# A change to a kernel

A Trainium2 kernel in raw Bass. Each change is traced through the code before it is run; then its result is given, and at the end why.

## The inputs

From the reference program:

~~~python
D_MODEL = 1024
BATCH = 1
SEQ = 1024
DEPTH = 2
N_META = 16
HEAD_DIM = 64
RWKV_HEADS = 8
RWKV_WIDTH = RWKV_HEADS * HEAD_DIM
DECAY_LORA = 64
ICLR_LORA = 64
GATE_LORA = 160
GN_EPS = 64e-5
MLA_HEADS = 8
QK_NOPE_DIM = 64
QK_ROPE_DIM = 32
V_HEAD_DIM = 64
Q_LORA_RANK = 256
KV_LORA_RANK = 256
ROPE_THETA = 10000.0
ATTN_BLOCK = 128
MLA_WIDTH = MLA_HEADS * V_HEAD_DIM
D_FF = 2816
CONV_WIDTH = 3
N_BRANCHES = 2
RWKV_COLS = 3 * RWKV_WIDTH + DECAY_LORA + ICLR_LORA + GATE_LORA
MLA_COLS = Q_LORA_RANK + KV_LORA_RANK + QK_ROPE_DIM
GATE_COLS = N_BRANCHES * D_MODEL
IN_COLS = RWKV_COLS + MLA_COLS + GATE_COLS
DEEPNORM_ALPHA = float((2 * DEPTH) ** 0.25)
DEEPNORM_BETA = float((8 * DEPTH) ** -0.25)
LN_EPS = 1e-5
RMS_EPS = 1e-6
kernel_name = "hybrid_rwkv7_mla_convffn_deepnorm"
~~~

The reference program's inputs, by name, type and shape:

~~~text
x: float32 [1, 1024, 1024]
meta_tokens: float32 [16, 1024]
ln_in_g: float32 [1024]
ln_in_b: float32 [1024]
w_in: float32 [2, 1024, 4416]
mu_shift: float32 [2, 1824]
w0: float32 [2, 512]
w_lora_up: float32 [2, 64, 512]
a0: float32 [2, 512]
a_lora_up: float32 [2, 64, 512]
g_lora_up: float32 [2, 160, 512]
k_k: float32 [2, 512]
k_a: float32 [2, 512]
r_k: float32 [2, 8, 64]
lnx_g: float32 [2, 512]
lnx_b: float32 [2, 512]
q_norm_g: float32 [2, 256]
w_uq: float32 [2, 256, 768]
kv_norm_g: float32 [2, 256]
w_uk: float32 [2, 256, 512]
w_uv: float32 [2, 256, 512]
w_proj_rwkv: float32 [2, 512, 1024]
w_proj_mla: float32 [2, 512, 1024]
w_out: float32 [2, 1024, 1024]
ln1_g: float32 [2, 1024]
ln1_b: float32 [2, 1024]
w_up: float32 [2, 1024, 5632]
conv_w: float32 [2, 3, 5632]
conv_b: float32 [2, 5632]
w_down: float32 [2, 2816, 1024]
ln2_g: float32 [2, 1024]
ln2_b: float32 [2, 1024]
~~~

## The kernel

This version passes the check below. Parts that the changes do not touch are left out, as marked.

~~~python
import itertools
import math
from contextlib import ExitStack
import concourse.bass as bass
from concourse import mybir
F32 = mybir.dt.float32
F32R = mybir.dt.float32r
ACT = mybir.ActivationFunctionType
ALU = mybir.AluOpType
AX = mybir.AxisListType
P = 128
DM = 1024
SEQ = 1024
META = 16
T = SEQ + META
DEPTH = 2
KD = DM // P
NB = 3
NW = 348
TP = NB * NW
# ... lines 21 to 23 left out
BLK = 128
NKB = (T + BLK - 1) // BLK
QG = ((0, 384), (384, 768), (768, T))
NG = len(QG)
# ... lines 28 to 33 stand in the diff
DECAY_LORA, ICLR_LORA, GATE_LORA = 64, 64, 160
# ... lines 35 to 38 left out
NOPE, ROPE = 64, 32
QK = NOPE + ROPE
# ... lines 41 to 43 left out
FF = 2816
# ... lines 45 to 47 left out
KF = FT // 2
MF = KD // 2
# ... lines 50 to 61 left out
def rows_of(b):
    return min(BLK, T - b * BLK)
def blocks_in(G):
    return range(QG[G][0] // BLK, (QG[G][1] + BLK - 1) // BLK)
# ... lines 66 to 68 left out
    def __init__(self, sem, credit=0, step=1):
        self.sem, self.credit, self.step = sem, credit, step
    def of(self, n):
        return n * self.step + self.credit * self.step
# ... lines 73 to 76 left out
        self.sem, self.names, self.per, self.at = sem, list(names), len(names), 0
# ... lines 78 to 80 left out
    def did(self, ins, name):
        assert self.names[self.at] == name, (self.names[self.at], name)
        self.at = (self.at + 1) % self.per
        ins.then_inc(self.sem, 1)
    def of(self, i, name, back=0):
        value = i * self.per + (1 - back) * self.per + self.names.index(name) + 1
        assert not isinstance(value, int) or value > 0, (i, name, back)
        return value
# ... lines 89 to 97 left out
        self.block = self.block_cm.__enter__()
# ... lines 99 to 105 left out
def build(nc, a, out):
    ds = bass.ds
    cursor = [0]
    def place(name, shape, dt, at):
        n = 4
        for s in shape[1:]:
            n *= s
        t = nc.alloc_sbuf_tensor_at(name, shape, dt, offset=at)
        cursor[0] = at + (n + 31) // 32 * 32
        return t
    def after(name, shape, dt=F32):
        return place(name, shape, dt, cursor[0])
    cursor[0] = 16512
    h_hi = after("h_hi", [P, KD, TP], F32R)
    low_tiles_at = cursor[0]
    h_lo = after("h_lo", [P, KD, TP], F32R)
    w_at = cursor[0]
    w_raw = [after(f"w_raw{i}", [P, 1024]) for i in range(2)]
    w_hi, w_lo = [], []
# ... lines 125 to 134 left out
    consts = after("consts", [P, 5])
# ... lines 136 to 138 left out
    psum = nc.alloc_psum_tensor("psum", [P, 8, 512], F32)
    pset = [psum[:, 0:NB, 0:NW], psum[:, NB:2 * NB, 0:NW]]
    def dram(name, shape):
        return nc.dram_tensor(name, shape, F32, kind="Internal").ap()
# ... lines 143 to 145 left out
    ymla_d = dram("ymla_scratch", [RT, P, TP])
# ... lines 147 to 163 left out
    def product(bank, kt, lhs_hi, lhs_lo, rhs_hi, rhs_lo, ready=None):
        last = None
        for k in range(kt):
            if ready is not None:
                ready(k)
            passes = ((lhs_hi, rhs_hi), (lhs_hi, rhs_lo), (lhs_lo, rhs_hi))
            for q, (w, x) in enumerate(passes):
                for n in range(NB):
                    last = nc.tensor.matmul(bank[:, n, :], w(k), x(k)[:, nrange(n)],
                                            start=(k == 0 and q == 0),
                                            stop=(k == kt - 1 and q == 2))
        return last
# ... lines 176 to 188 left out
    def keep_warm(bank, n):
        for _ in range(n):
            nc.tensor.matmul(psum[0:CH, bank, 0:4 * CH], ident[0:CH, 0:CH], pair_mask[:, :], start=True, stop=True)
    def product32(bank, pairs):
        last = None
# ... lines 194 to 209 left out
    def split_next(pool, u, hi_done, lo_done, width=1024):
        nc.gpsimd.tensor_tensor(w_hi[u][:, 0:width], w_raw[u][:, 0:width], consts[:, 4:5].broadcast_to([P, width]), ALU.mult).then_inc(hi_done, 1)
        pool.wait_ge(hi_done, u + 1)
        nc.gpsimd.tensor_tensor(w_lo[u][:, 0:width], w_raw[u][:, 0:width], w_hi[u][:, 0:width], ALU.subtract).then_inc(lo_done, 1)
        pool.wait_ge(lo_done, u + 1)
    def stream(s5):
        loaded0, loaded1, hi_done, split, used = s5
# ... lines 217 to 219 left out
    def wtile(slot, kt, w=P, off=0):
        return lambda k: slot[:, k * w + off:k * w + off + P]
# ... lines 222 to 224 left out
    def hk(t):
        return lambda k: t[:, k, :]
# ... lines 227 to 232 left out
        raw = w_raw[0][:, :].rearrange("p (k n) -> p k n", k=KD)
        return [(raw[:, :, c:c + n], w[:, :, at:at + n]) for c, n, at in mix]
    cursor[0] = base + 4 * (TP + 1) + 12
# ... lines 236 to 243 left out
    inv = after("inv", [P, 2 * KD])
# ... lines 245 to 271 left out
    with Phase(nc, "const_loaded", "inv_loaded", "act_steps", "dve_steps", "pool_steps", "pe_tr", "pe_rows", "rows_loaded", "first0_in", "first1_in", "ident_in", "first_up", "diag_zero", "diag_in",
# ... lines 273 to 277 left out
        acts, dves, pools = Steps(act_s, act_names), Steps(dve_s, dve_names), Steps(pool_s, pool_names)
# ... lines 279 to 341 left out
                    dves.did(nc.vector.tensor_copy(inv[:, :], psum[:, 7, 0:2 * KD]), "inv")
# ... lines 343 to 372 left out
            act.wait_ge(dves.sem, dves.of(0, "inv"))
# ... lines 374 to 378 left out
            act.wait_ge(acts.sem, acts.of(0, "inv"))
# ... lines 380 to 418 left out
        def _(pe):
# ... lines 420 to 433 left out
            def first(n, k):
# ... lines 435 to 445 left out
                        pe.wait_ge(dves.sem, dves.of(0, "inv"))
# ... lines 447 to 481 left out
    y_landed = [landing("y_landed", l, 0) for l in range(DEPTH)]
    rkv_landed = [landing("rkv_landed", l, 1) for l in range(DEPTH)]
    gate_landed = [landing("gate_landed", l, 2) for l in range(DEPTH)]
    def layer(l):
        w_in_v = a["w_in"][l].rearrange("(k p) n -> p k n", p=P)
        vecs = vecs_of[l]
        cursor[0] = base
# ... lines 489 to 508 left out
                 ("kn", 0), ("kn", 1), ("kn", 2), ("kn", 3)]
# ... lines 510 to 530 stand in the diff
        dve_names = ["gd1pad", "n0", "n1", "ra", "rb", "rr", "n2", "n3"]
# ... lines 532 to 538 stand in the diff
            u_acts = Steps(sm[11], [f"cp{n}" for n in copied] + [f"v{c}" for c in range(0, NC, 2)])
# ... lines 540 to 545 stand in the diff
                sp.wait_ge(tri_zero, 1)
# ... lines 547 to 571 left out
                def head_rows(m, n):
                    kind, i = tiles[n]
# ... lines 574 to 585 left out
                for c in range(NC):
                    who = u_acts if c % 2 == 0 else u_dves
# ... lines 588 to 597 left out
                for s in range(2):
                    sp.wait_ge(stored_a[s], 32 * len(copied) // 2)
# ... lines 600 to 612 stand in the diff
                    if u >= 3:
                        pe.wait_ge(split, u - 2)
                    product(pset[t % 2], KD, wtile(w_hi3[u % 3], KD), wtile(w_lo3[u % 3], KD), hk(h_hi), hk(h_lo)).then_inc(used, 1)
# ... lines 616 to 632 left out
                for n, (kind, i) in enumerate(tiles):
# ... lines 634 to 640 left out
                    if n >= 2:
                        kb, ib = tiles[n - 2]
# ... lines 643 to 648 left out
                for c in range(NC):
                    if c >= 2:
                        who = u_acts if c % 2 == 0 else u_dves
                        pe.wait_ge(who.sem, who.of(0, f"v{c - 2}"))
                    for k in range(LT):
# ... lines 654 to 660 stand in the diff
                def latent_tile(n, u, t, slot):
                    act.wait_ge(used, u + 1)
# ... lines 663 to 693 left out
                for c in range(0, NC, 2):
                    act.wait_ge(up_tile, len(tiles) + c + 1)
# ... lines 696 to 704 stand in the diff
                nc.vector.memset(tri[:, :], 0.0).then_inc(tri_zero, 1)
# ... lines 706 to 732 left out
                dve.wait_ge(tri_in, 16 * 6)
                nc.vector.tensor_scalar(mask_row, tri[:, 0:BLK], -BIG, None, ALU.mult).then_inc(early_done, 1)
# ... lines 735 to 758 stand in the diff
        row_bytes = (4 * TP + 31) // 32 * 32
# ... lines 760 to 768 stand in the diff
        PS = NS // RT
# ... lines 770 to 779 left out
        def rows_in(G):
            return [(b, e, x) for b in blocks_in(G) for e in range(2) for x in range(len(row_parts(b)))]
# ... lines 782 to 820 stand in the diff
                act_n += [f"hi{g + 1}_{HALF_AT[s][0]}{HALF_AT[s][1]}_{h}" for h in range(2)]
            for x, b, e, part in rows:
                dve_n += [max_names(x, b, e)[part]] + ([f"mx{x}_{b}_{e}"] if part else [])
# ... lines 824 to 831 stand in the diff
                if steps[n][2] or steps[n][1] == 0:
                    pool_n.append(f"add{n}")
# ... lines 834 to 857 stand in the diff
                return 4 + ring_no[x] % 2
            def ring_taken(x):
# ... lines 860 to 866 stand in the diff
                return 6 + group_no(n) % 2
            @block.sync
            def _(sp):
# ... lines 870 to 877 left out
                def load_values(g):
                    if g >= 2:
                        sp.wait_ge(pes.sem, pes.of(0, f"O{PS * (g - 1) - 1}"))
                    cols = slice(g * P, (g + 1) * P)
                    full = (NKB - 1) * BLK
                    sp.dma_start(vh[g % 2][:, 0:NKB - 1, :], v_rows[0:full, cols].rearrange("(b p) d -> p b d", p=BLK)).then_inc(v_in[g % 2], 16)
# ... lines 884 to 891 stand in the diff
                for u in range(2):
                    sp.dma_start(kview(KD)(w_raw[u]), w_in_v[:, :, 3 * RW + u * P:3 * RW + (u + 1) * P]).then_inc(next_in, 16)
                for g in range(RT):
# ... lines 895 to 898 left out
                    if g + 2 < RT:
# ... lines 900 to 921 stand in the diff
                        pool.wait_ge(pes.sem, pes.of(0, "RS{}_{}".format(*divmod(gi - 2, NG))))
                    if n and not (c == 1 and G):
                        pool.wait_ge(pools.sem, pools.of(0, f"add{n - 1}"))
# ... lines 925 to 944 stand in the diff
                        pools.did(nc.gpsimd.tensor_tensor(k_lo[p][1][:, :], k_raw[p][1][:, :], k_hi[p][1][0:QK, :], ALU.subtract), f"lo{g + 1}_k1")
            @block.tensor
            def _(pe):
                pes.give(pe)
                mm = nc.tensor.matmul
                def rows_of_scores(g, b, e, part):
                    m = row_no[g, b, e, part]
                    rows, (lo, hi) = rows_of(b), row_parts(b)[part]
                    if g and b == 0:
                        for x in "kq":
                            pe.wait_ge(acts.sem, acts.of(0, f"hi{g}_{x}{e}_1"))
                    if m >= 2:
                        pe.wait_ge(dves.sem, dves.of(0, row_taken(m - 2)))
                    q = q_hi[g % 2][e][0:QK, b * BLK:b * BLK + rows]
                    for at in range(lo, hi, 512):
                        end = min(at + 512, hi)
                        last = mm(row_view(m, at - lo, end - lo, rows), q, k_hi[g % 2][e][0:QK, at:end], start=True, stop=True)
                    if hi == b * BLK + rows:
# ... lines 963 to 977 stand in the diff
                    x, p = ("S", n, e), g % 2
                    if ring_taken(x):
                        pe.wait_ge(acts.sem, acts.of(0, ring_taken(x)))
                    if c == 0:
                        pe.wait_ge(acts.sem, acts.of(0, f"mc{g}_{G}_{e}"))
                    if n == PS and e == 0:
# ... lines 984 to 995 stand in the diff
                        last = mm(psum[0:kb, ring_bank(x), 0:kb], ident_r[0:kb, 0:kb], mask_col[0:kb, 0:kb], start=False, stop=True, skip_group_check=True)
                    pes.did(last, f"S{n}_{e}")
                def outputs(n):
                    g, G, c = steps[n]
                    q0, w, off, kb = cut(n)
                    if n % PS == 0:
                        pe.wait_ge(v_in[g % 2], 32 * (g // 2 + 1))
                    if c == 0 and group_no(n) >= 2:
                        pe.wait_ge(dves.sem, dves.of(0, "y{}_{}".format(*divmod(group_no(n) - 2, NG))))
# ... lines 1005 to 1011 stand in the diff
                    x = ("RS", g, G)
                    gi, w = NG * g + G, QG[G][1] - QG[G][0]
                    pe.wait_ge(acts.sem, acts.of(0, ring_taken(x)))
                    pe.wait_ge(pools.sem, pools.of(0, f"add{g * PS + END_OF[G]}"))
# ... lines 1016 to 1024 stand in the diff
# ... lines 1025 to 1028 left out
                    for x in shifts_at(n):
# ... lines 1030 to 1061 stand in the diff
                    for e in range(2):
# ... lines 1063 to 1067 left out
                    if s in HALF_AT and g + 1 < RT:
# ... lines 1069 to 1072 left out
                        for h in range(2):
                            cols = slice(h * TP // 2, (h + 1) * TP // 2)
                            acts.did(nc.scalar.activation(dst[p][e][0:QK, cols], src[p][e][:, cols], ACT.Copy), f"hi{g + 1}_{x}{e}_{h}")
# ... lines 1076 to 1093 stand in the diff
                    if g:
                        dve.wait_ge(acts.sem, acts.of(0, f"hi{g}_{x}{e}_1"))
# ... lines 1096 to 1114 stand in the diff
                        maximum(*r)
# ... lines 1116 to 1120 left out
        cursor[0] = rwkv_base
# ... lines 1122 to 1128 left out
        cursor[0] = rwkv_base
# ... lines 1130 to 1146 left out
        with Phase(nc, "raw0_loaded", "raw1_loaded", "hi_done", "split", "used", "act_pre", "dve_pre",
# ... lines 1148 to 1150 left out
            loaded, hi_done, split, used = stream(sm[0:5])
# ... lines 1152 to 1154 left out
            next_in = sm[10]
# ... lines 1156 to 1158 left out
            sums = Steps(sm[21], [f"{n}{k}" for k in range(KF) for n in ("s1_", "s3_", "s2_", "s4_")])
            w_dn = a["w_down"][l]
            @block.sync
            def _(sp):
# ... lines 1163 to 1174 left out
                for u in range(nt):
# ... lines 1176 to 1178 left out
                    elif u >= 2:
                        wsum_store(u - 2)
# ... lines 1181 to 1187 stand in the diff
                sp.wait_ge(outs[0].sem, outs[0].of(RT + 1))
# ... lines 1189 to 1221 left out
            def _(pe):
# ... lines 1223 to 1229 stand in the diff
                        pe.wait_ge(apre.sem, apre.of(0, ("raw_a", "raw_b")[s]))
# ... lines 1231 to 1286 left out
        cursor[0] = gate_end
        gst = [after(f"gst{i}", [P, TP]) for i in range(2)]
        rest_at = cursor[0]
        cursor[0] = rwkv_base
# ... lines 1291 to 1295 left out
        cursor[0] = rest_at
# ... lines 1297 to 1316 left out
        pe_n, act_n, dve_n = [], ["sq0"], []
# ... lines 1318 to 1363 left out
                def blocks_in(j):
                    if j:
                        sp.wait_ge(dves.sem, dves.of(0, f"I{j - 1}_t"))
                    sp.wait_ge(adg_out.sem, adg_out.of(j + 1))
                    sp.dma_start(blk[:, :, :], adg_d[j].rearrange("b u s i -> (b u) s i")).then_inc(blk_in.sem, 16)
# ... lines 1369 to 1617 left out
        cursor[0] = rwkv_base
        cursor[0] = chunks_end
# ... lines 1620 to 1624 left out
        cursor[0] = w_at
# ... lines 1626 to 1638 left out
        pe_n, act_n, dve_n = [], [], []
# ... lines 1640 to 1765 left out
                def outputs(c):
                    a_, t_ = am[c % 3], tokc[c % 2]
                    for j in range(RT):
                        for e in range(2):
                            dst = psum[e * HD:(e + 1) * HD, B_S1, j * CH:(j + 1) * CH]
                            mm(dst, t_[:, j, e * HD:(e + 1) * HD], a_[:, 2 * j + e, 3 * CH:4 * CH], start=False, stop=False, skip_group_check=True)
                        for e in range(2):
                            dst = psum[e * HD:(e + 1) * HD, B_S1, j * CH:(j + 1) * CH]
                            last = mm(dst, un[:, 2 * j + e, :], a_[:, 2 * j + e, CH:2 * CH], start=False, stop=True, skip_group_check=True)
                    pes.did(last, f"O{c}")
# ... lines 1776 to 1908 left out
        cursor[0] = rwkv_base + (4 * RT * TP + 31) // 32 * 32
# ... lines 1910 to 1935 left out
        early_hi = place("early_hi", [P, 1024], F32R, low_row[0] + 32)
        early_lo = place("early_lo", [P, 1024], F32R, low_row[0] + 32 + 4096)
        early_raw = place("early_raw", [P, 1024], F32, low_row[0] + 32 + 4096)
        cursor[0] = low_row[2] + ROW
# ... lines 1940 to 1942 left out
        NCONV = 2
# ... lines 1944 to 1946 left out
        PRODUCTS = ("P1", "P6", "P2", "P5", "P7", "P3", "P4")
# ... lines 1948 to 1995 left out
        ring_d, _ = pieces("ring_d", 2, TOP + KF * PAIR)
        assert TOP + KF * PAIR + 4 * PAIR <= 229344
        ring_e, _ = pieces("ring_e", 1, low_row[1])
        ring = ring_a + ring_b + ring_c + ring_d + ring_e
# ... lines 2000 to 2009 left out
        cursor[0] = lsq_end
# ... lines 2011 to 2014 left out
        cursor[0] = lsq_end
# ... lines 2016 to 2460 left out
        CONV, FAST = range(NCONV), range(NCONV, FT)
        LAST_ORDER = ("P1", "P6", "P5", "P2", "P7", "P3", "P4")
        LAST = FT - 1
        pe_n = [f"{x_}{p}" for p in CONV for x_ in "gv"] + [f"{n}_{p}" for p in FAST for n in (PRODUCTS if p < LAST else LAST_ORDER)]
        act_n, dve_n = [], []
# ... lines 2466 to 2490 left out
        with Phase(nc, "m_raw0_loaded", "m_raw1_loaded", "m_hi_done", "m_split", "m_used", "o_steps", "n1_pe", "n1_act", "n1_dve",
# ... lines 2492 to 2534 left out
            BLOCK_AT = {1: (0, 1), 2: (1, 1), 4: (1, 0)}
# ... lines 2536 to 3113 left out
                def low(j):
                    dve.wait_ge(ga.sem, ga.of(0, f"hi{j}"))
                    gd.did(nc.vector.tensor_tensor(y_lo[:, j, :], gt[j % 2][:, :], y_hi[:, j, :], ALU.subtract), f"lo{j}")
# ... lines 3117 to 3402 left out
~~~

## The check

Each version is built for the chip and then run in the instruction-level simulator with its race detector on. The run must end, and the outputs must be finite and agree with the reference within bounds. A version can fail by a data race, a semaphore race, a deadlock, NaN or inf, wrong values, a read of memory that it has not written, or a refusal by the build. The simulator fills memory that was never written with NaN and refuses most reads of bytes that still belong to an earlier tile.

## Change 1, to the kernel above

~~~diff
--- before.py
+++ after.py
@@ -28,6 +28,8 @@
 QW = 384
 END_OF = (2, 8, 17)
 BIG = float(2 ** 100)
+NSH = 3
+NPT = 4
 HD = 64
 RW = HEADS * HD
 RT = RW // P
@@ -510,21 +512,23 @@
         copied = [n for n, (kind, _) in enumerate(tiles) if kind in ("qn", "kn")]
         rot = [after(f"rot{i}", [P, TP]) for i in range(2)]
         vst = [after(f"vst{i}", [CH, RW]) for i in range(2)]
-        pair_at = 229344 - 4 * (4 * TP + 16) - 2 * 4 * BLK
+        pair_at = 229376 - 4 * (4 * TP + 16) - 2 * 4 * BLK - 448
         assert cursor[0] <= pair_at, (cursor[0], pair_at)
         cursor[0] = pair_at
         q_raw0 = [after(f"q_raw0{e}", [QK, TP]) for e in range(2)]
         k_raw0 = [after(f"k_raw0{e}", [QK, TP]) for e in range(2)]
         masks_at = cursor[0]
+        row_bytes = (4 * TP + 31) // 32 * 32
         tri = after("tri", [P, 2 * BLK])
         masks_r = place("masks_r", [P, 2 * BLK], F32R, masks_at)
         mask_row, mask_col = masks_r[:, 0:BLK], masks_r[:, BLK:2 * BLK]
-        assert cursor[0] <= 229344
+        nm = [after("nm0", [P, NSH, 32 + NSH], F32R)]
+        assert cursor[0] <= 229376
         cursor[0] = early_at
         q_hi0, k_hi0 = [], []
         for e in range(2):
-            q_hi0.append(after(f"q_hi0{e}", [QK + 1, TP], F32R))
-            k_hi0.append(after(f"k_hi0{e}", [QK + 1, TP], F32R))
+            q_hi0.append(after(f"q_hi0{e}", [QK + NSH, TP], F32R))
+            k_hi0.append(after(f"k_hi0{e}", [QK + NSH, TP], F32R))
         assert cursor[0] == ident_at
         ident_r = place("ident_r", [P, P], F32R, ident_at)
         act_names = ["cp0", "sq0", "cp1", "sq1", "cp2", "sq2", "ln_q", "exp_q", "cp3", "sq3", "gd1", "ln_k", "exp_k"]
@@ -532,7 +536,7 @@
         with Phase(nc, "raw0_loaded", "raw1_loaded", "hi_done", "split", "used", "act_steps", "dve_steps", "pe_tile",
                    "mla_w", "kr_out", "tables",
                    "u_act_steps", "u_dve_steps", "up_tile", "stored_a0", "stored_a1", "stored_r", "stored_v0", "stored_v1",
-                   "tri_zero", "tri_in", "pair0_in", "pair1_in", "early_done") as (block, sm):
+                   "tri_zero", "tri_in", "pair0_in", "pair1_in", "early_done", "early0_hi", "early1_hi", "early_lo", "first_rows", "first_max") as (block, sm):
             hi_done, split, used = sm[2:5]
             acts, dves = Steps(sm[5], act_names), Steps(sm[6], dve_names)
             pe_tile, mla_w, kr_out, tables = sm[7:11]
@@ -540,6 +544,7 @@
             u_dves = Steps(sm[12], [f"{x}{i}" for i in range(2) for x in ("ra", "rb", "rr")] + [f"v{c}" for c in range(1, NC, 2)])
             up_tile, stored_a, stored_r, stored_v = sm[13], sm[14:16], sm[16], sm[17:19]
             tri_zero, tri_in, pair_in, early_done = sm[19], sm[20], sm[21:23], sm[23]
+            early_hi, early_lo, first_rows, first_max = sm[24:26], sm[26], sm[27], sm[28]
             @block.sync
             def _(sp):
                 full, rest = slice(0, CH), slice(CH, BLK)
@@ -600,13 +605,23 @@
                     sp.wait_ge(stored_v[s], 16 * NC // 2)
                 sp.wait_ge(stored_r, 16 * 8)
                 sp.wait_ge(tri_in, 16 * 6)
-                sp.wait_ge(early_done, 9)
+                sp.wait_ge(early_done, 6)
+                sp.wait_ge(early_lo, 4)
+                sp.wait_ge(first_max, 6)
             @block.gpsimd
             def _(pool):
                 for n in range(2):
                     nc.gpsimd.tensor_tensor(w_hi[n][:, :], w_raw[1 - n][:, :], consts[:, 4:5].broadcast_to([P, 1024]), ALU.mult).then_inc(hi_done, 1)
                     pool.wait_ge(hi_done, n + 1)
                     nc.gpsimd.tensor_tensor(w_lo[n][:, :], w_raw[1 - n][:, :], w_hi[n][:, :], ALU.subtract).then_inc(split, 1)
+                nc.gpsimd.memset(nm[0][:, :, :].bitcast(F32), 0.0).then_inc(early_done, 1)
+                for e in range(2):
+                    for x, (raw, hi) in enumerate(((k_raw0[e], k_hi0[e]), (q_raw0[e], q_hi0[e]))):
+                        if e and x:
+                            continue
+                        pool.wait_ge(early_hi[e], 2)
+                        low = place(f"{'kq'[x]}_lo_first{e}", [QK, TP], F32R, pair_at + row_bytes * (e + 2 * (1 - x)))
+                        nc.gpsimd.tensor_tensor(low[:, :], raw[:, :], hi[0:QK, :], ALU.subtract).then_inc(early_lo, 1)
             @block.tensor
             def _(pe):
                 def tile(u, t):
@@ -654,7 +669,18 @@
                         last = nc.tensor.matmul(psum[0:CH, 6 + c % 2, :], latent[:, LT + k, c * CH:(c + 1) * CH], w_uv[:, k, :], start=(k == 0), stop=(k == LT - 1))
                     last.then_inc(up_tile, 1)
                 pe.wait_ge(u_acts.sem, u_acts.of(0, f"cp{copied[-1]}"))
-                keep_warm(0, 4)
+                pe.wait_ge(early_done, 6)
+                m = 0
+                for b in blocks_in(0):
+                    for e in range(2):
+                        pe.wait_ge(early_hi[e], 2)
+                        if m >= 2:
+                            pe.wait_ge(first_max, m - 1)
+                        n, block = (b + 1) * BLK, slice(b * BLK, (b + 1) * BLK)
+                        nc.tensor.matmul(psum[:, 2 * (m % 2), 0:n], q_hi0[e][0:QK, block], k_hi0[e][0:QK, 0:n], start=True, stop=True)
+                        nc.tensor.matmul(psum[:, 2 * (m % 2), b * BLK:n], ident_r[:, :], mask_row, start=False, stop=True, skip_group_check=True).then_inc(first_rows, 1)
+                        m += 1
+                keep_warm(7, 2)
             @block.scalar
             def _(act):
                 acts.give(act)
@@ -696,9 +722,10 @@
                     if c >= 2:
                         act.wait_ge(stored_v[0], 16 * (c // 2))
                     u_acts.did(nc.scalar.activation(vst[0][:, :], psum[0:CH, 6, :], ACT.Copy), f"v{c}")
-                act.wait_ge(pair_in[0], 32)
-                for dst, raw in ((q_hi0[0], q_raw0[0]), (k_hi0[0], k_raw0[0])):
-                    nc.scalar.activation(dst[0:QK, :], raw[:, :], ACT.Copy).then_inc(early_done, 1)
+                    if c == 6:
+                        act.wait_ge(pair_in[0], 32)
+                        for dst, raw in ((q_hi0[0], q_raw0[0]), (k_hi0[0], k_raw0[0])):
+                            nc.scalar.activation(dst[0:QK, :], raw[:, :], ACT.Copy).then_inc(early_hi[0], 1)
             @block.vector
             def _(dve):
                 dves.give(dve)
@@ -735,24 +762,34 @@
                 nc.vector.tensor_scalar(mask_col, tri[:, BLK:2 * BLK], 1.0, BIG, ALU.subtract, ALU.mult).then_inc(early_done, 1)
                 nc.vector.tensor_copy(ident_r[:, :], ident[:, :]).then_inc(early_done, 1)
                 for e in range(2):
-                    nc.vector.memset(k_hi0[e][QK:QK + 1, :].bitcast(F32), 1.0).then_inc(early_done, 1)
+                    nc.vector.memset(k_hi0[e][QK:QK + NSH, :].bitcast(F32), 1.0).then_inc(early_done, 1)
                 for c in range(1, NC, 2):
                     dve.wait_ge(up_tile, len(tiles) + c + 1)
                     if c >= 2:
                         dve.wait_ge(stored_v[1], 16 * (c // 2))
                     u_dves.did(nc.vector.tensor_copy(vst[1][:, :], psum[0:CH, 7, :]), f"v{c}")
-                dve.wait_ge(pair_in[1], 32)
-                for dst, raw in ((q_hi0[1], q_raw0[1]), (k_hi0[1], k_raw0[1])):
-                    nc.vector.tensor_copy(dst[0:QK, :], raw[:, :]).then_inc(early_done, 1)
+                    if c == 7:
+                        dve.wait_ge(pair_in[1], 32)
+                        for dst, raw in ((q_hi0[1], q_raw0[1]), (k_hi0[1], k_raw0[1])):
+                            nc.vector.tensor_copy(dst[0:QK, :], raw[:, :]).then_inc(early_hi[1], 1)
+                m = 0
+                for b in blocks_in(0):
+                    for e in range(2):
+                        dve.wait_ge(first_rows, m + 1)
+                        nc.vector.tensor_reduce(nm[0][:, b, 32 * e:32 * e + 1], psum[:, 2 * (m % 2), 0:(b + 1) * BLK], AX.X, ALU.max, negate=True).then_inc(first_max, 1)
+                        m += 1
+                dve.wait_ge(early_hi[1], 2)
+                low = place("q_lo_first1", [QK, TP], F32R, pair_at + row_bytes)
+                nc.vector.tensor_tensor(low[:, :], q_raw0[1][:, :], q_hi0[1][0:QK, :], ALU.subtract).then_inc(early_lo, 1)
         cursor[0] = rwkv_base
         vh = [after(f"vh{p}", [P, NKB, P]) for p in range(2)]
         racc = [after(f"racc{p}", [P, 2, QW]) for p in range(2)]
-        nm = [after(f"nm{e}", [P, NKB], F32R) for e in range(2)]
+        nm.append(after("nm1", [P, NSH, 32 + NSH], F32R))
         nm_last = [after(f"nm_last{e}", [P, 2]) for e in range(2)]
         assert cursor[0] <= early_at
         cursor[0] = ident_at + 512
-        q_hi = [q_hi0, [after(f"q_hi1{e}", [QK + 1, TP], F32R) for e in range(2)]]
-        k_hi = [k_hi0, [after(f"k_hi1{e}", [QK + 1, TP], F32R) for e in range(2)]]
+        q_hi = [q_hi0, [after(f"q_hi1{e}", [QK + NSH, TP], F32R) for e in range(2)]]
+        k_hi = [k_hi0, [after(f"k_hi1{e}", [QK + NSH, TP], F32R) for e in range(2)]]
         raw1_at = cursor[0]
         q_raw = [q_raw0, [after(f"q_raw1{e}", [QK, TP]) for e in range(2)]]
         k_raw = [k_raw0, [after(f"k_raw1{e}", [QK, TP]) for e in range(2)]]
@@ -760,9 +797,8 @@
         q_lo = [[place(f"q_lo{p}{e}", [QK, TP], F32R, (pair_at, raw1_at)[p] + row_bytes * e) for e in range(2)] for p in range(2)]
         k_lo = [[place(f"k_lo{p}{e}", [QK, TP], F32R, (pair_at, raw1_at)[p] + row_bytes * (2 + e)) for e in range(2)] for p in range(2)]
         cursor[0] = raw1_at + 4 * row_bytes
-        pt = [after(f"pt{i}", [P, 2, QW]) for i in range(3)]
-        yst = [after(f"yst{G}", [P, hi - lo + (TP - T if hi == T else 0)]) for G, (lo, hi) in enumerate(QG)]
-        rinv = after("rinv", [P, QW])
+        pt = [after(f"pt{i}", [P, 2, QW]) for i in range(NPT)]
+        yst = [after(f"yst{p}", [P, QW]) for p in range(2)]
         assert cursor[0] <= pair_at, (cursor[0], pair_at)
         steps = [(g, G, c) for g in range(RT) for G in range(NG) for c in range(blocks_of(G).stop)]
         NS = len(steps)
@@ -782,39 +818,47 @@
         def rows_at(n):
             g, s = divmod(n, PS)
             ahead = rows_in(0) + rows_in(1)
+            own = rows_in(2)
             if g == 0 and s < 3:
                 return [(0, *r) for r in rows_in(1)[2 * s:2 * s + 2]]
             if s < 8:
-                own = rows_in(2)
-                first, more = (s, 1) if g else ((2 * (s - 3), 2) if s < 6 else (s, 1))
+                first, more = ((2 * (s - 3), 2) if s < 6 else (s, 1)) if g == 0 else ((s // 2) + s - 1, 1 + s % 2) if 0 < s < 6 else (0, 0)
                 return [(g, *r) for r in own[first:first + more]]
             if g + 1 < RT and 11 <= s < 17:
                 return [(g + 1, *r) for r in ahead[2 * (s - 11):2 * (s - 11) + 2]]
             return []
         def shifts_at(n):
             g, s = divmod(n, PS)
-            return [(g, 1)] if s == 2 else [(g, 2)] if s == 8 else [(g + 1, 0)] if s == 16 and g + 1 < RT else []
+            if s == 15 and g + 1 < RT:
+                return [(g + 1, 0)]
+            return [(g, 1)] if s == (1 if g else 2) else [(g, 2)] if s == (7 if g else 8) else []
         def sums_at(n):
             g, s = divmod(n, PS)
-            return [(g, 0)] if s == 5 else [(g, 1)] if s == 11 else [(g - 1, 2)] if s == 2 and g else []
+            return [(g, 0)] if s == 6 else [(g, 1)] if s == 12 else [(g - 1, 2)] if s == 1 and g else []
+        def outputs_at(n):
+            return [n - 2, n - 1] if n >= 2 and n % 2 == 0 else []
+        def quarter_at(n):
+            g, s = divmod(n, PS)
+            return (g, s - 10) if g < 2 and 10 <= s < 14 else None
         HALF_AT = {7: ("k", 0), 8: ("q", 0), 9: ("k", 1), 10: ("q", 1)}
         LOW_AT = {12: ("q", 0), 14: ("k", 0), 16: ("q", 1)}
         POOL_LOW_AT = 13
+        def maxima_col(g, b, e):
+            return nm[(NG * g + b // NG) % 2][0:rows_of(b), b % NG, 32 * e:32 * e + 1]
         def max_names(g, b, e):
             return [f"mx{g}_{b}_{e}"] if len(row_parts(b)) == 1 else [f"mx{g}_{b}_{e}a", f"mx{g}_{b}_{e}b"]
         pe_n, act_n, dve_n, pool_n = [], [], [], []
         for n in range(-1, NS):
             g = n // PS
-            rows = rows_at(n) if n >= 0 else [(0, *r) for r in rows_in(0)]
+            rows = rows_at(n) if n >= 0 else []
             shifts = shifts_at(n) if n >= 0 else [(0, 0)]
             sums = sums_at(n) if n >= 0 else []
             s = n % PS if n >= 0 else None
             if n >= 0:
                 pe_n += [f"S{n}_{e}" for e in range(2)]
                 act_n += [f"exp{n}_{e}" for e in range(2)]
-            pe_n += [f"R{r[0]}_{r[1]}_{r[2]}_{r[3]}" for r in rows] + [f"M{x}_{G}_{e}" for x, G in shifts for e in range(2)] + [f"RS{x}_{G}" for x, G in sums]
-            if n > 0:
-                pe_n.append(f"O{n - 1}")
+            pe_n += [f"R{r[0]}_{r[1]}_{r[2]}_{r[3]}" for r in rows] + [f"M{x}_{G}" for x, G in shifts] + [f"RS{x}_{G}" for x, G in sums]
+            pe_n += [f"O{m}" for m in outputs_at(n)]
             act_n += [f"mc{x}_{G}_{e}" for x, G in shifts for e in range(2)]
             act_n += [f"rc{x}_{G}" for x, G in sums]
             if s in HALF_AT and g + 1 < RT:
@@ -824,8 +868,7 @@
             for x, G in sums:
                 dve_n += [f"inv{x}_{G}", f"y{x}_{G}"]
             if n < 0:
-                dve_n += [f"lo0_q{e}" for e in range(2)]
-                pool_n += [f"lo0_k{e}" for e in range(2)] + [f"one{e}" for e in range(2)]
+                pool_n += [f"zero{p}" for p in range(1, 2)] + [f"one{e}" for e in range(2)]
             else:
                 if s in LOW_AT and g + 1 < RT:
                     dve_n.append(f"lo{g + 1}_{LOW_AT[s][0]}{LOW_AT[s][1]}")
@@ -834,24 +877,24 @@
                 if s == POOL_LOW_AT and g + 1 < RT:
                     pool_n.append(f"lo{g + 1}_k1")
         last_group = (RT - 1, NG - 1)
-        pe_n += [f"O{NS - 1}", "RS{}_{}".format(*last_group)]
+        pe_n += [f"O{NS - 2}", f"O{NS - 1}", "RS{}_{}".format(*last_group)]
         act_n.append("rc{}_{}".format(*last_group))
         dve_n += ["inv{}_{}".format(*last_group), "y{}_{}".format(*last_group)]
-        with Phase(nc, "pe_steps", "act_steps", "dve_steps", "pool_steps", "qk00_in", "qk01_in", "qk10_in", "qk11_in", "v0_in", "v1_in", "y0_out", "y1_out",
-                   "next_in", "next_hi", "next_lo", "pads") as (block, sm):
+        with Phase(nc, "pe_steps", "act_steps", "dve_steps", "pool_steps", "qk00_in", "qk01_in", "qk10_in", "qk11_in", "v0_in", "v1_in", "y0_out",
+                   "next_in", "next_hi", "next_lo", "pads", "next_tile") as (block, sm):
             pes, acts, dves, pools = Steps(sm[0], pe_n), Steps(sm[1], act_n), Steps(sm[2], dve_n), Steps(sm[3], pool_n)
-            qk_in, v_in, y_out = (sm[4:6], sm[6:8]), sm[8:10], (sm[10], sm[11], y_landed[l])
-            next_in, next_hi, next_lo, pads = sm[12:16]
+            qk_in, v_in, y_out = (sm[4:6], sm[6:8]), sm[8:10], (sm[10], y_landed[l])
+            next_in, next_hi, next_lo, pads, next_tile = sm[11:16]
             def row_view(m, lo, hi, rows):
                 return psum[0:rows, 2 * (m % 2):2 * (m % 2) + 2, :].rearrange("p b n -> p (b n)")[:, lo:hi]
-            row_order = [(0, *r) for r in rows_in(0)] + [r for n in range(NS) for r in rows_at(n)]
+            row_order = [r for n in range(NS) for r in rows_at(n)]
             row_no = {r: m for m, r in enumerate(row_order)}
             def row_taken(m):
                 g, b, e, part = row_order[m]
                 return max_names(g, b, e)[part]
-            ring = [("M", 0, 0, e) for e in range(2)]
+            ring = [("M", 0, 0)]
             for n in range(NS):
-                ring += [("S", n, e) for e in range(2)] + [("M", *x, e) for x in shifts_at(n) for e in range(2)] + [("RS", *x) for x in sums_at(n)]
+                ring += [("S", n, e) for e in range(2)] + [("M", *x) for x in shifts_at(n)] + [("RS", *x) for x in sums_at(n)]
             ring.append(("RS", *last_group))
             ring_no = {x: m for m, x in enumerate(ring)}
             def ring_bank(x):
@@ -860,7 +903,7 @@
                 if ring_no[x] < 2:
                     return None
                 kind, *which = ring[ring_no[x] - 2]
-                return {"S": "exp", "M": "mc", "RS": "rc"}[kind] + "_".join(map(str, which))
+                return {"S": "exp", "M": "mc", "RS": "rc"}[kind] + "_".join(map(str, which)) + ("_1" if kind == "M" else "")
             def added(n):
                 return f"add{n}" if steps[n][2] or steps[n][1] == 0 else f"add{n + 1}"
             def y_bank(n):
@@ -884,8 +927,9 @@
                     sp.dma_start(vh[g % 2][0:T - full, NKB - 1, :], v_rows[full:T, cols]).then_inc(v_in[g % 2], 16)
                 def store_group(g, G):
                     sp.wait_ge(dves.sem, dves.of(0, f"y{g}_{G}"))
-                    lo, w = QG[G][0], yst[G].shape[1]
-                    sp.dma_start(ymla_d[g, :, lo:lo + w], yst[G][:, :]).then_inc(y_out[G], 16)
+                    p, (lo, hi) = (NG * g + G) % 2, QG[G]
+                    hi = TP if hi == T else hi
+                    sp.dma_start(ymla_d[g, :, lo:hi], yst[p][:, 0:hi - lo]).then_inc(y_out[p], 16)
                 load_values(0)
                 load_heads(1)
                 load_values(1)
@@ -900,22 +944,21 @@
                         load_heads(g + 2)
                         load_values(g + 2)
                 store_group(RT - 1, 2)
-                for G in range(2):
-                    sp.wait_ge(y_out[G], 16 * RT)
+                sp.wait_ge(y_out[0], 16 * (RT * NG // 2))
             @block.gpsimd
             def _(pool):
                 pools.give(pool)
+                pools.did(nc.gpsimd.memset(nm[1][:, :, :].bitcast(F32), 0.0), "zero1")
+                pool.wait_ge(pools.sem, pools.of(0, "zero1"))
                 for e in range(2):
-                    pools.did(nc.gpsimd.tensor_tensor(k_lo[0][e][:, :], k_raw[0][e][:, :], k_hi[0][e][0:QK, :], ALU.subtract), f"lo0_k{e}")
-                for e in range(2):
-                    pools.did(nc.gpsimd.memset(k_hi[1][e][QK:QK + 1, :].bitcast(F32), 1.0), f"one{e}")
+                    pools.did(nc.gpsimd.memset(k_hi[1][e][QK:QK + NSH, :].bitcast(F32), 1.0), f"one{e}")
                 def add(n):
                     g, G, c = steps[n]
                     q0, w, off, kb = cut(n)
                     if c == 0 and G:
                         return
                     gi = group_no(n)
-                    acc_, now = racc[gi % 2], pt[n % 3]
+                    acc_, now = racc[gi % 2], pt[n % NPT]
                     for e in range(2):
                         pool.wait_ge(acts.sem, acts.of(0, f"exp{n}_{e}"))
                     if c == (0 if G == 0 else 1) and gi >= 2:
@@ -925,20 +968,24 @@
                     if c == 0:
                         ins = nc.gpsimd.tensor_copy(acc_[:, :, 0:w], now[:, :, 0:w])
                     elif c == 1 and G:
-                        ins = nc.gpsimd.tensor_tensor(acc_[:, :, 0:w], pt[(n - 1) % 3][:, :, 0:w], now[:, :, 0:w], ALU.add)
+                        ins = nc.gpsimd.tensor_tensor(acc_[:, :, 0:w], pt[(n - 1) % NPT][:, :, 0:w], now[:, :, 0:w], ALU.add)
                     else:
                         part = acc_[0:kb, :, off:off + w]
                         ins = nc.gpsimd.tensor_tensor(part, part, now[0:kb, :, 0:w], ALU.add)
                     pools.did(ins, f"add{n}")
                 pool.wait_ge(pools.sem, pools.of(0, "one1"))
                 add(0)
-                pool.wait_ge(next_in, 32)
-                for u in range(2):
-                    split_next(pool, u, next_hi, next_lo)
                 for n in range(NS):
                     g, s = divmod(n, PS)
                     if n:
                         add(n)
+                    if quarter_at(n):
+                        u, q = quarter_at(n)
+                        cols = slice(256 * q, 256 * q + 256)
+                        pool.wait_ge(next_in, 32)
+                        nc.gpsimd.tensor_tensor(w_hi[u][:, cols], w_raw[u][:, cols], consts[:, 4:5].broadcast_to([P, 256]), ALU.mult).then_inc(next_hi, 1)
+                        pool.wait_ge(next_hi, 4 * u + q + 1)
+                        nc.gpsimd.tensor_tensor(w_lo[u][:, cols], w_raw[u][:, cols], w_hi[u][:, cols], ALU.subtract).then_inc(next_lo, 1)
                     if s == POOL_LOW_AT and g + 1 < RT:
                         p = (g + 1) % 2
                         pool.wait_ge(acts.sem, acts.of(0, f"hi{g + 1}_k1_1"))
@@ -963,15 +1010,16 @@
                         last = mm(row_view(m, hi - lo - rows, hi - lo, rows), ident_r[0:rows, 0:rows], mask_row[0:rows, 0:rows], start=False, stop=True, skip_group_check=True)
                     pes.did(last, f"R{g}_{b}_{e}_{part}")
                 def shift_rows(g, G):
-                    for e in range(2):
-                        x = ("M", g, G, e)
-                        if ring_taken(x):
-                            pe.wait_ge(acts.sem, acts.of(0, ring_taken(x)))
-                        for b in blocks_in(G):
-                            pe.wait_ge(dves.sem, dves.of(0, f"mx{g}_{b}_{e}"))
-                            rows, at = rows_of(b), b * BLK - QG[G][0]
-                            last = mm(psum[0:1, ring_bank(x), at:at + rows], nm[e][0:rows, b:b + 1], ident_r[0:rows, 0:rows], start=True, stop=True)
-                        pes.did(last, f"M{g}_{G}_{e}")
+                    x = ("M", g, G)
+                    if ring_taken(x):
+                        pe.wait_ge(acts.sem, acts.of(0, ring_taken(x)))
+                    for b in blocks_in(G):
+                        if (g, G) != (0, 0):
+                            for e in range(2):
+                                pe.wait_ge(dves.sem, dves.of(0, f"mx{g}_{b}_{e}"))
+                        rows, at = rows_of(b), b * BLK - QG[G][0]
+                        last = mm(psum[0:32 + NSH, ring_bank(x), at:at + rows], nm[(NG * g + G) % 2][0:rows, b - blocks_in(G)[0], :], ident_r[0:rows, 0:rows], start=True, stop=True)
+                    pes.did(last, f"M{g}_{G}")
                 def scores(n, e):
                     g, G, c = steps[n]
                     q0, w, off, kb = cut(n)
@@ -984,12 +1032,12 @@
                         pe.wait_ge(pools.sem, pools.of(0, "one1"))
                     out = psum[0:kb, ring_bank(x), 0:w]
                     keys, cols = slice(c * BLK, c * BLK + kb), slice(q0, q0 + w)
-                    mm(out, k_hi[p][e][0:QK + 1, keys], q_hi[p][e][0:QK + 1, cols], start=True, stop=False, skip_group_check=True)
-                    if n % PS == 0:
+                    mm(out, k_hi[p][e][0:QK + NSH, keys], q_hi[p][e][0:QK + NSH, cols], start=True, stop=False, skip_group_check=True)
+                    if n and n % PS == 0:
                         pe.wait_ge(dves.sem, dves.of(0, f"lo{g}_q{e}"))
                     mm(out, k_hi[p][e][0:QK, keys], q_lo[p][e][:, cols], start=False, stop=False, skip_group_check=True)
-                    if n % PS == 0:
-                        who = pools if g == 0 or e else dves
+                    if n and n % PS == 0:
+                        who = pools if e else dves
                         pe.wait_ge(who.sem, who.of(0, f"lo{g}_k{e}"))
                     last = mm(out, k_lo[p][e][:, keys], q_hi[p][e][0:QK, cols], start=False, stop=True, skip_group_check=True)
                     if c in blocks_in(G):
@@ -1005,7 +1053,7 @@
                     for e in range(2):
                         pe.wait_ge(acts.sem, acts.of(0, f"exp{n}_{e}"))
                     for e in range(2):
-                        last = mm(psum[e * HD:(e + 1) * HD, y_bank(n), off:off + w], vh[g % 2][0:kb, c, e * HD:(e + 1) * HD], pt[n % 3][0:kb, e, 0:w],
+                        last = mm(psum[e * HD:(e + 1) * HD, y_bank(n), off:off + w], vh[g % 2][0:kb, c, e * HD:(e + 1) * HD], pt[n % NPT][0:kb, e, 0:w],
                                   start=(c == 0), stop=(c == blocks_of(G).stop - 1), skip_group_check=True)
                     pes.did(last, f"O{n}")
                 def row_sums(g, G):
@@ -1016,9 +1064,6 @@
                     for e in range(2):
                         last = mm(psum[e * HD:(e + 1) * HD, ring_bank(x), 0:w], ones[:, 0:HD], racc[gi % 2][:, e, 0:w], start=True, stop=True)
                     pes.did(last, f"RS{g}_{G}")
-                for r in rows_in(0):
-                    rows_of_scores(0, *r)
-                keep_warm(7, 2)
                 shift_rows(0, 0)
                 keep_warm(7, 2)
                 for n in range(NS):
@@ -1030,32 +1075,38 @@
                         shift_rows(*x)
                     for x in sums_at(n):
                         row_sums(*x)
-                    if n:
-                        outputs(n - 1)
+                    for m in outputs_at(n):
+                        outputs(m)
+                outputs(NS - 2)
                 outputs(NS - 1)
-                keep_warm(0, 2)
-                row_sums(*last_group)
+                pe.wait_ge(dves.sem, dves.of(0, row_taken(len(row_order) - 1)))
+                pe.wait_ge(next_lo, 8)
+                def between(k):
+                    if k == 2:
+                        row_sums(*last_group)
+                product(pset[0], KD, wtile(w_hi[0], KD), wtile(w_lo[0], KD), hk(h_hi), hk(h_lo), between).then_inc(next_tile, 1)
+                pe.wait_ge(next_tile, 1)
             @block.scalar
             def _(act):
                 acts.give(act)
                 def exponent(n, e):
                     q0, w, off, kb = cut(n)
                     act.wait_ge(pes.sem, pes.of(0, f"S{n}_{e}"))
-                    if n >= 3:
-                        act.wait_ge(pes.sem, pes.of(0, f"O{n - 3}"))
-                        act.wait_ge(pools.sem, pools.of(0, added(n - 3)))
-                    acts.did(nc.scalar.activation(pt[n % 3][0:kb, e, 0:w], psum[0:kb, ring_bank(("S", n, e)), 0:w], ACT.Exp), f"exp{n}_{e}")
+                    if n >= NPT:
+                        act.wait_ge(pes.sem, pes.of(0, f"O{n - NPT}"))
+                        act.wait_ge(pools.sem, pools.of(0, added(n - NPT)))
+                    acts.did(nc.scalar.activation(pt[n % NPT][0:kb, e, 0:w], psum[0:kb, ring_bank(("S", n, e)), 0:w], ACT.Exp), f"exp{n}_{e}")
                 def shift_out(g, G):
                     lo, hi = QG[G]
+                    act.wait_ge(pes.sem, pes.of(0, f"M{g}_{G}"))
                     for e in range(2):
-                        act.wait_ge(pes.sem, pes.of(0, f"M{g}_{G}_{e}"))
-                        acts.did(nc.scalar.activation(q_hi[g % 2][e][QK:QK + 1, lo:hi], psum[0:1, ring_bank(("M", g, G, e)), 0:hi - lo], ACT.Copy), f"mc{g}_{G}_{e}")
+                        acts.did(nc.scalar.activation(q_hi[g % 2][e][QK:QK + NSH, lo:hi], psum[32 * e:32 * e + NSH, ring_bank(("M", g, G)), 0:hi - lo], ACT.Copy), f"mc{g}_{G}_{e}")
                 def sums_out(g, G):
                     gi, w = NG * g + G, QG[G][1] - QG[G][0]
                     act.wait_ge(pes.sem, pes.of(0, f"RS{g}_{G}"))
-                    if gi:
-                        act.wait_ge(dves.sem, dves.of(0, "y{}_{}".format(*divmod(gi - 1, NG))))
-                    acts.did(nc.scalar.activation(rinv[:, 0:w], psum[:, ring_bank(("RS", g, G)), 0:w], ACT.Copy), f"rc{g}_{G}")
+                    if gi >= 2:
+                        act.wait_ge(y_out[gi % 2], 16 * (gi // 2))
+                    acts.did(nc.scalar.activation(yst[gi % 2][:, 0:w], psum[:, ring_bank(("RS", g, G)), 0:w], ACT.Copy), f"rc{g}_{G}")
                 shift_out(0, 0)
                 for n in range(NS):
                     g, s = divmod(n, PS)
@@ -1076,18 +1127,20 @@
                 sums_out(*last_group)
             @block.vector
             def _(dve):
-                nc.vector.memset(yst[NG - 1][:, T - QG[NG - 1][0]:], 0.0).then_inc(pads, 1)
                 dves.give(dve)
                 def maximum(g, b, e, part):
                     m = row_no[g, b, e, part]
                     rows, (lo, hi), names = rows_of(b), row_parts(b)[part], max_names(g, b, e)
                     dve.wait_ge(pes.sem, pes.of(0, f"R{g}_{b}_{e}_{part}"))
-                    dst = nm[e][0:rows, b:b + 1] if len(names) == 1 else nm_last[e][0:rows, part:part + 1]
+                    col = maxima_col(g, b, e)
+                    if (g, b) == (0, 3) and not e:
+                        dve.wait_ge(pools.sem, pools.of(0, "zero1"))
+                    dst = col if len(names) == 1 else nm_last[e][0:rows, part:part + 1]
                     dves.did(nc.vector.tensor_reduce(dst, row_view(m, 0, hi - lo, rows), AX.X, ALU.max, negate=True), names[part])
                     if part:
                         for name in names:
                             dve.wait_ge(dves.sem, dves.of(0, name))
-                        dves.did(nc.vector.tensor_tensor(nm[e][0:rows, b:b + 1], nm_last[e][0:rows, 0:1], nm_last[e][0:rows, 1:2], ALU.min), f"mx{g}_{b}_{e}")
+                        dves.did(nc.vector.tensor_tensor(col, nm_last[e][0:rows, 0:1], nm_last[e][0:rows, 1:2], ALU.min), f"mx{g}_{b}_{e}")
                 def low(g, x, e):
                     p = g % 2
                     lo, raw, hi = (k_lo, k_raw, k_hi) if x == "k" else (q_lo, q_raw, q_hi)
@@ -1096,19 +1149,15 @@
                     dves.did(nc.vector.tensor_tensor(lo[p][e][:, :], raw[p][e][:, :], hi[p][e][0:QK, :], ALU.subtract), f"lo{g}_{x}{e}")
                 def divide(g, G):
                     gi, w = NG * g + G, QG[G][1] - QG[G][0]
+                    y = yst[gi % 2]
                     dve.wait_ge(acts.sem, acts.of(0, f"rc{g}_{G}"))
-                    dves.did(nc.vector.reciprocal(rinv[:, 0:w], rinv[:, 0:w]), f"inv{g}_{G}")
+                    if G == NG - 1:
+                        nc.vector.memset(y[:, w:w + TP - T], 0.0).then_inc(pads, 1)
+                        dve.wait_ge(pads, g + 1)
+                    dves.did(nc.vector.reciprocal(y[:, 0:w], y[:, 0:w]), f"inv{g}_{G}")
                     dve.wait_ge(dves.sem, dves.of(0, f"inv{g}_{G}"))
                     dve.wait_ge(pes.sem, pes.of(0, f"O{g * PS + END_OF[G]}"))
-                    if g:
-                        dve.wait_ge(y_out[G], 16 * g)
-                    elif G == NG - 1:
-                        dve.wait_ge(pads, 1)
-                    dves.did(nc.vector.tensor_tensor(yst[G][:, 0:w], psum[:, 6 + gi % 2, 0:w], rinv[:, 0:w], ALU.mult), f"y{g}_{G}")
-                for r in rows_in(0):
-                    maximum(0, *r)
-                for e in range(2):
-                    low(0, "q", e)
+                    dves.did(nc.vector.tensor_tensor(y[:, 0:w], psum[:, 6 + gi % 2, 0:w], y[:, 0:w], ALU.mult), f"y{g}_{G}")
                 for n in range(NS):
                     g, s = divmod(n, PS)
                     for r in rows_at(n):
@@ -1181,7 +1230,7 @@
                         if u < KF:
                             wsum_load(u)
                 wsum_store(KF - 1)
-                sp.wait_ge(y_landed[l], 16 * RT)
+                sp.wait_ge(y_landed[l], 16 * (RT * NG // 2))
                 sp.dma_start(w_l[0:DECAY_LORA, :], a["w_lora_up"][l, :, 0:P]).then_inc(lora_in, 16)
                 sp.dma_start(w_l[DECAY_LORA:P, :], a["a_lora_up"][l, :, 0:P]).then_inc(lora_in, 16)
                 sp.dma_start(reset[:, :], a["c_reset"]).then_inc(next_in, 16)
@@ -1223,7 +1272,7 @@
                 def tile(u, s):
                     pe.wait_ge(split.sem, split.of(u + 1))
                     product(pset[s], KD, wtile(w_hi[s], KD), wtile(w_lo[s], KD), hk(h_hi), hk(h_lo)).then_inc(used.sem, 1)
-                tile(0, 0)
+                pe.sem_inc(used.sem, 1)
                 tile(1, 1)
                 with pe.Fori(0, nt // 2) as i:
                     for s in range(2):
~~~

### Trace

1. Hunks in order.
- Constants NSH=3 and NPT=4.
- `pair_at` moves down and `nm0` goes at the top of SBUF. q_hi0/k_hi0 get QK+3 partitions.
- Phase one gains early0_hi, early1_hi, early_lo, first_rows and first_max. Its SP end waits change.
- Pool does a memset of nm0 and three low subtractions. PE computes the six first row blocks in banks 0 and 2.
- ACT and DVE make the high copies at c==6 and c==7. DVE makes six maxima and one low part.
- Attention: nm1, four pt slots, two yst slots and no rinv. Schedules change for rows, shifts, sums and outputs. M covers both heads.
- The next weights are split in quarters. PE runs the next phase's tile 0 at the end. The next phase replaces `tile(0, 0)` by `pe.sem_inc(used.sem, 1)` and waits for 96 on y_landed.

2. Top of SBUF. TP=1044, so a row is 4176 bytes, padded to 4192, and `4 * TP + 16` is also 4192. pair_at = 229376-16768-1024-448 = 211136, a multiple of 32. The four raws end at 227904 and the masks at 228928. nm0 is 3*35*4=420 bytes, padded to 448, giving 229376. The assert holds with equality. The skill page on SBUF gives 224 KiB active, which is 229376, and the last real byte lies at 229347. The old code stopped at 229344; no printed line places anything above that.

3. Middle space. pt grows by 3072. yst plus rinv shrink from 5728 to 3072, so the net is +416, and pair_at is 416 lower. The assert is tighter by 832 bytes. nm1 and nm_last take 512 where 192 was used, so the early_at assert is tighter by 320. ident_at and early_at are set in omitted lines, so neither total can be formed.

4. Phase-one semaphores. The Phase list puts early0_hi at 24, early1_hi at 25, early_lo at 26, first_rows at 27 and first_max at 28; the slices agree. early_done gets one from Pool, then mask_row, mask_col, ident_r and two memsets, which is 6. PE waits for all 6. early_lo gets two from Pool for e=0, one for k of e=1 and one from DVE, total 4. first_max ends at 6.

5. Are the in-place low writes ordered after the readers of raw? Pool waits `early_hi[e], 2`, meaning both high copies are complete. The addresses are k: pair_at+row*(2+e), q: pair_at+row*e, which match the raws and the later q_lo/k_lo. DVE's own q1 waits early_hi[1]. PE reads only q_hi0/k_hi0.

6. Can ACT at c==6 block on pair_in? If SP issued the pair loads only after every v store, ACT would hold v8 and SP would hold for v8: a deadlock. The load lines stand in omitted 588 to 597 (or earlier), so their place is not visible. The final stored_a wait follows them, which indicates loads guarded by partial counts. No printed line shows a cycle.

7. PE first rows. m=0..5 use banks 0,2,0,2,0,2 with n up to 384, inside a bank. Are banks 0 to 2 free? `cp{copied[-1]}` is waited on, and ACT is strict FIFO. m>=2 waits first_max m-1, the maximum two blocks back. The mask add has start=False on columns that the same start matmul set. keep_warm(7,2) follows a wait for first_max>=4, whose DVE instructions come behind the last bank-7 copy on a FIFO engine. The local name `block` in that function does not disturb the decorators outside.

8. nm contents. Columns 0 and 32 hold maxima; 1, 2, 33 and 34 must be zero. nm0's memset is inside early_done 6, ahead of first_rows and so of DVE. For nm1, the first DVE write is (0,3,e=0), which waits `zero1`. M produces psum[0:35]. ACT reads partitions 0..2 and 32..34 into 96..98. The k rows are all ones, so the sum is shift+0+0, the former value. Block 8 uses 16 rows only.

9. nm reuse. Group gi uses nm[gi%2]. M(0,0) precedes everything. Group 2 rows start at s=3; group 3 rows (nm1) at s=11, after M(0,1) at s=2; group 4 rows (nm0) at s=14, after M(0,2) at s=8. For g=1, group 5 rows (nm1) start at s=1, after M(1,0) at 15. Group 6 rows (nm0) at s=11 come after M(1,1) at s=1, and group 7 (nm1) after M(1,2) at s=7. DVE waits on an R behind that M, and matmuls complete in order.

10. Row coverage for g>=1: s=1 gives rows 0,1; s=2 gives 2; s=3 gives 3,4; s=4 gives 5; s=5 gives 6,7. That is eight, with block 8 in two parts. For g=0, s=3..5 give six, then one each at 6 and 7. M(g,2) comes after, and scores of that group start at s=9.

11. Ring. M is one entry, and the successor waits `mc{g}_{G}_1`, the second ACT reader. PE and ACT both go S/exp, M/mc, RS/rc, so the banks 4/5 agree.

12. Outputs and pt. O(n-4) is issued at step n-2 for even n and n-3 for odd n, before S(n), so exp's waits make no cycle. O9 at step 10 waits y0_0, whose RS is at step 6. O8 is at step 10 and RS(0,1) at 12; O17 at 18 and RS(0,2) at 19. O21 at 22 needs y0_2. The ends O70 and O71 come after the loop, matching pe_n.

13. yst. rc(gi) waits 16*(gi//2) on its own parity, exactly the stores up to gi-2. Twelve groups give six stores each, 96; both final waits say 96. The memset goes behind rc and is waited on with `pads, g + 1`. Reciprocal and multiply in place have an `inv` wait between them. SP's store of gi-2 precedes what rc needs as far as printed; part of SP's loop and the body of `load_heads` are omitted. Only the last odd store is in flight at the phase end. yst1 lies 1536 bytes above old yst2, and the next phase's layout is not printed.

14. Next tile. Quarters at g=0,1 and s=10..13 give eight increments, and PE waits for 8. PE waits for the last maximum, so banks 0 to 3 are free on a FIFO engine. RS at k==2 goes to ring bank 4 or 5, apart from the open group in banks 0 to 2. `next_tile` is waited on, so the product is complete before the barrier. The next phase raises used to 1, then tile 1 goes to pset[1]. Nothing printed overwrites banks 0 to 2 before the reader, though lines 1231 to 1286 are left out.

15. Weighing. No fault follows from printed lines. Residual risks are the pair loads' place on SP against the c==6 wait, the hidden space totals (832 and 320 bytes tighter), and the top 32 bytes. The riskiest new access is the in-place low write over raw, closed by `pool.wait_ge(early_hi[e], 2)`. The forecast is a pass.

Verdict before the run: it passes the check (chance of passing: 77 in 100).

### Result

The version read memory that it had not written, or went out of bounds.

~~~text
RuntimeError: Attempt to read data for sbuf tensor q_lo00_1537 (id: 96) accessed memory that's potentially conflicting with
  - q_lo_first0_967 (line 115, 
~~~

## Trying a fix

The read goes through `q_lo00`, the attention phase's tile, while its bytes still belong to `q_lo_first0`; the message is cut after "line 115, ". In phase one, Pool writes the low parts through tiles made by `place(f"{'kq'[x]}_lo_first{e}", ...)`, and DVE writes `q_lo_first1`. The later `q_lo` and `k_lo` lists place new tiles for p=0 at the same addresses. The change dropped the `lo0_` writes, so the first `scores` reads four tiles that nobody wrote. Equal addresses do not make them one tile. A repair must give writer and reader one handle for all of q0, q1, k0 and k1. Placing the four beside the raws before the Phase does this and keeps the early subtraction; restoring the attention writes would undo it.

~~~diff
--- before.py
+++ after.py
@@ -525,4 +525,6 @@
         nm = [after("nm0", [P, NSH, 32 + NSH], F32R)]
         assert cursor[0] <= 229376
+        q_lo0 = [place(f"q_lo0{e}", [QK, TP], F32R, pair_at + row_bytes * e) for e in range(2)]
+        k_lo0 = [place(f"k_lo0{e}", [QK, TP], F32R, pair_at + row_bytes * (2 + e)) for e in range(2)]
         cursor[0] = early_at
         q_hi0, k_hi0 = [], []
@@ -621,5 +623,5 @@
                             continue
                         pool.wait_ge(early_hi[e], 2)
-                        low = place(f"{'kq'[x]}_lo_first{e}", [QK, TP], F32R, pair_at + row_bytes * (e + 2 * (1 - x)))
+                        low = (k_lo0, q_lo0)[x][e]
                         nc.gpsimd.tensor_tensor(low[:, :], raw[:, :], hi[0:QK, :], ALU.subtract).then_inc(early_lo, 1)
             @block.tensor
@@ -780,5 +782,5 @@
                         m += 1
                 dve.wait_ge(early_hi[1], 2)
-                low = place("q_lo_first1", [QK, TP], F32R, pair_at + row_bytes)
+                low = q_lo0[1]
                 nc.vector.tensor_tensor(low[:, :], q_raw0[1][:, :], q_hi0[1][0:QK, :], ALU.subtract).then_inc(early_lo, 1)
         cursor[0] = rwkv_base
@@ -795,6 +797,6 @@
         k_raw = [k_raw0, [after(f"k_raw1{e}", [QK, TP]) for e in range(2)]]
         row_bytes = (4 * TP + 31) // 32 * 32
-        q_lo = [[place(f"q_lo{p}{e}", [QK, TP], F32R, (pair_at, raw1_at)[p] + row_bytes * e) for e in range(2)] for p in range(2)]
-        k_lo = [[place(f"k_lo{p}{e}", [QK, TP], F32R, (pair_at, raw1_at)[p] + row_bytes * (2 + e)) for e in range(2)] for p in range(2)]
+        q_lo = [q_lo0, [place(f"q_lo1{e}", [QK, TP], F32R, raw1_at + row_bytes * e) for e in range(2)]]
+        k_lo = [k_lo0, [place(f"k_lo1{e}", [QK, TP], F32R, raw1_at + row_bytes * (2 + e)) for e in range(2)]]
         cursor[0] = raw1_at + 4 * row_bytes
         pt = [after(f"pt{i}", [P, 2, QW]) for i in range(NPT)]
~~~

All four first low parts are now written and read through the same tiles, at unchanged addresses, so the ownership conflict closes. The new placements stand before `cursor[0] = early_at`, which resets the cursor, and move no total. Raw and low tiles already alternate by writes in the accepted kernel. The remaining risk is a later fault that this stop hid: the store of `yst[1]` still in flight at the phase end, or the early next tile's hidden surroundings. Chance of passing: 80 in 100.

The patched version passed the check.

The run confirms that shared handles remove the refusal; it was not run on a chip. Addresses, instructions and waits are unchanged, so the patch only quiets the ownership check and gives nothing up. The try says "the first `scores` reads four tiles"; one `scores(n, e)` call reads two, and the four are reached over both heads. The forecast's remark that raw and low tiles already alternate rests on left-out load lines.

## Why change 1 failed

The deciding rule comes from the stated check: most reads of bytes that still belong to an earlier tile are refused, and ownership follows the tile that was written, not the address. Before the change the attention phase wrote `q_lo[0]` and `k_lo[0]` itself, and `scores` waited for those writes.

By the code a chip would read the intended low parts in either version: same addresses, shape and dtype, with `sp.wait_ge(early_lo, 4)` before the phase ends. The only objection shown is the checker's.

The trace in hindsight. Step 5 went wrong. It says that the addresses "match the raws and the later q_lo/k_lo" and treats equal addresses as enough. The diff shows `dve_n += [f"lo0_q{e}" ...]` deleted. Asking who writes `q_lo[0]` through its own handle before `scores(0, 0)` gives no one.

Step 1 lists the low subtractions but not the removed writes as a loss of the only writers through those handles before the first `scores`. Step 15 repeats the error by closing the riskiest access with `pool.wait_ge(early_hi[e], 2)`. That wait orders the write after the high copies and says nothing about the later reader's tensor. Its sentence "No fault follows from printed lines" is false: the two placements, the deleted writes and the stated check are all printed.

The byte sums in steps 2 and 3 and the group and output counts in steps 9 and 12 recount correctly. The trace named no second fault, and the patched version showed none.

To carry over. When a change moves a write into an earlier phase, check that the later reader uses the same tensor handle as the new writer. Under this checker, a second `place` at the same address does not inherit the data.
